# A change to a kernel

A Trainium2 kernel in Tile. Each change is traced through the code before it is run; then its result is given, and at the end why.

## The inputs

From the reference program:

~~~python
D_MODEL = 1024
BATCH = 1
SEQ = 512
DEPTH = 2
GRID_W = 64
CTX_LEN = 256
N_Q_HEADS = 8
N_KV_HEADS = 2
GQA_GROUP = N_Q_HEADS // N_KV_HEADS
HEAD_DIM = 128
ATTN_WIDTH = N_Q_HEADS * HEAD_DIM
KV_WIDTH = N_KV_HEADS * HEAD_DIM
ROPE_THETA = 10000.0
ROPE_FREQS = HEAD_DIM // 4
Q_BLOCK = 128
ATTN_SCALE = 1.0 / math.sqrt(HEAD_DIM)
GMLP_WIDTH = D_MODEL
GMLP_GROUPS = 4
GMLP_GROUP_DIM = GMLP_WIDTH // GMLP_GROUPS
CHUNK = 128
CONV_WIDTH = D_MODEL
CONV_KERNEL = 31
CONV_PAD = CONV_KERNEL // 2
N_BRANCHES = 3
D_FF = 4 * D_MODEL
EPS = 1e-6
Q_OFF = 0
K_OFF = Q_OFF + ATTN_WIDTH
V_OFF = K_OFF + KV_WIDTH
GU_OFF = V_OFF + KV_WIDTH
GV_OFF = GU_OFF + GMLP_WIDTH
CG_OFF = GV_OFF + GMLP_WIDTH
GATE_OFF = CG_OFF + 2 * CONV_WIDTH
IN_COLS = GATE_OFF + N_BRANCHES * D_MODEL
DEPTH_2 = 1
HEAD_DIM_2 = 64
GDN_HEADS = 6
GDN_CONV = 4
GDN_CHUNK = 64
GDN_WIDTH = GDN_HEADS * HEAD_DIM_2
NSA_HEADS = 6
NSA_KV_HEADS = 2
NSA_GROUP = NSA_HEADS // NSA_KV_HEADS
CMP_LEN = 32
WINDOW = 512
def setup_inputs(seed=0):
    out = dict(first_inputs(seed))
    for name, value in second_inputs(seed + 1).items():
        if name != "x":
            out[name + "_2"] = value
    return out
def setup_inputs(seed=0):
    import zlib
    import numpy as np
    out = dict(_drawn_inputs(seed))
    spreads = {}
    factors = {'ctx': 4.208,
     'q_norm_g': 8.0,
     'k_norm_g': 8.0,
     'conv_b': 7.147,
     'conv_norm_b': 8.0,
     'norm_mix_2': 5.479,
     'gdn_norm_2': 8.0,
     'nsa_q_norm_2': 8.0,
     'nsa_k_norm_2': 8.0,
     'cmp_pos_2': 6.276,
     'norm_ffn_2': 4.411}
    for name, (base, spread) in spreads.items():
        noise = np.random.default_rng([zlib.crc32(name.encode()), seed]).standard_normal(out[name].shape)
        drawn = base * np.exp(spread * noise) if base else spread * noise
        out[name] = __import__('jax').numpy.asarray(drawn.astype(out[name].dtype))
    for name, factor in factors.items():
        out[name] = (out[name] * factor).astype(out[name].dtype)
    return out
~~~

## The kernel

This version passes the check below. Parts that the changes do not touch are left out, as marked.

~~~python
import math
from contextlib import ExitStack
import numpy as np
import concourse.bass as bass
import concourse.tile as tile
from concourse import mybir
F32 = mybir.dt.float32
F32R = mybir.dt.float32r
AF = mybir.ActivationFunctionType
ALU = mybir.AluOpType
AX = mybir.AxisListType.X
PSUM = bass.MemoryType.PSUM
DRAM = bass.MemoryType.DRAM
P = 128
D = 1024
KT = 8
S = 512
NCTX = 256
EPS = 1e-6
CW = 256
Q0, K0, V0, GU0, GV0, CG0, CG1, GA0, GG0, GC0 = (
    0, 1024, 1280, 1536, 2560, 3584, 4608, 5632, 6656, 7680)
PC_MIXPRE, PC_MIXPOST, PC_FFPRE, PC_FFPOST, PC_CB, PC_CNG, PC_CNB, PC_GN = range(0, 64, 8)
# ... lines 24 to 29 left out
class FM:
    def __init__(self, b, n, T, dt, name, new=None):
        self.b, self.n, self.T, self.dt, self.name = b, n, T, dt, name
        self.new = new or b.t
        self.per = S // T
        self.tiles = {}
    def k(self, i):
        t = i // self.per
        if t not in self.tiles:
            self.tiles[t] = self.new(f"{self.name}{t}", self.dt)
        o = (i % self.per) * self.T
        return self.tiles[t][:, o:o + self.T]
class Cols:
    def __init__(self, fm, c0, c1):
        self.fm, self.c0, self.c1, self.T = fm, c0, c1, c1 - c0
    def k(self, i):
        return self.fm.k(i)[:, self.c0:self.c1]
class Tiles:
    def __init__(self, tiles):
        self.tiles, self.T = tiles, S
    def k(self, i):
        return self.tiles[i]
HALVES = ((0, 256), (256, 512))
NB = {"n": 5, "e": 2, "wr": 4, "wh": 4, "wl": 4, "gl": 3, "sm": 32, "t": 51}
class Parts:
    def __init__(self, b, n, T, dt, name, new=None):
        self.T = T
        self.parts = [FM(b, n, 256, dt, f"{name}{i}", new) for i in range(T // 256)]
    def cut(self, c0, c1):
        return [(self.parts[a // 256], a, a + 256) for a in range(c0, c1, 256)]
class Stream:
    def __init__(self, name, T, ctx):
        self.name, self.T, self.nt, self.ctx = name, T, T // P, ctx
        self.halves = HALVES if T == S else ((0, T),)
def advance(g, n=1):
    for _ in range(n):
# ... lines 66 to 68 left out
def interleave(a, b, na, nb):
    la = lb = True
    while la or lb:
        la = la and advance(a, na)
        lb = lb and advance(b, nb)
class Builder:
    def __init__(self, es, tc, I):
# ... lines 76 to 81 stand in the diff
        self.sp = ent(tc.tile_pool(name="sp", bufs=4))
        self.tp = ent(tc.tile_pool(name="tp", bufs=NB["t"]))
        self.dp = ent(tc.tile_pool(name="dp", bufs=1, space=DRAM))
        self.bg = []
        self.bg_rate = 0.0
        self.bg_acc = 0.0
        self.in_bg = False
    def nm(self, name):
        self.uid += 1
        return f"{name}_{self.uid}"
    def fy(self, name, dt=F32):
        return self.xp.tile([P, S], dt, tag="fy", bufs=self.nfy, name=self.nm(name))
    def t(self, name, dt=F32):
        return self.tp.tile([P, S], dt, tag="t", name=self.nm(name))
    def n(self, name, T=S, dt=F32):
        return self.sp.tile([P, S], dt, tag="n", bufs=NB["n"], name=self.nm(name))[:, 0:T]
    def e(self, name, T=S, dt=F32):
        return self.sp.tile([P, S], dt, tag="e", bufs=NB["e"], name=self.nm(name))[:, 0:T]
    def psum(self, name="g"):
        return self.ps.tile([P, 512], F32, tag="g", bufs=4, name=self.nm(name))
    def psum2(self, name="s"):
        if self.ps_y:
            return self.ps.tile([P, 512], F32, tag="y", bufs=4, name=self.nm(name))
        return self.ps.tile([P, 1024], F32, tag="s2", bufs=2, name=self.nm(name))
    def small(self, n, name="sm"):
        return self.sp.tile([P, 24], F32, tag="sm", bufs=NB["sm"], name=self.nm(name))[:, 0:n]
    def tick(self, w=1.0):
        if self.in_bg:
            return
        self.bg_acc += self.bg_rate * w
        while self.bg and self.bg_acc >= 1.0:
            self.bg_acc -= 1.0
            self.run_bg()
    def run_bg(self):
        self.in_bg = True
        self.bg.pop(0)()
        self.in_bg = False
    def flush_bg(self):
        while self.bg:
            self.run_bg()
        self.bg_acc = 0.0
    def keeping(self, load, passes=2, num=KT):
        kept = {}
        def run(number):
            n = NB["wh"] if number < passes - 1 else 0
            ks = list(range(num))[::-1] if number % 2 else list(range(num))
            for i, k in enumerate(ks):
                W = kept.pop(k, None)
                if W is None:
                    W = load(k)
                if i >= num - n:
                    kept[k] = W
# ... lines 134 to 141 stand in the diff
        lo = self.wp.tile([P, KT * P], F32R, tag="wl", bufs=NB["wl"], name=self.nm("wl"))[:, 0:n]
        nc.scalar.copy(hi, raw)
# ... lines 144 to 149 stand in the diff
        raw = self.wp.tile([P, KT * P], F32, tag="wr", bufs=NB["wr"], name=self.nm("wr"))
        nc.sync.dma_start(raw, ap)
        for u in range(2):
            hi, lo = self.t("wth", F32R), self.t("wtl", F32R)
            self.split(raw[:, u * S:(u + 1) * S], hi, lo)
            r += [[w[:, k * P:(k + 1) * P] for w in (hi, lo)] for k in range(4)]
        return r
    def mm3(self, ps, a, b, start, stop):
        mm = self.nc.tensor.matmul
        mm(ps, a[0], b[0], start=start, stop=False)
        mm(ps, a[0], b[1], start=False, stop=False)
        mm(ps, a[1], b[0], start=False, stop=stop)
    def gemm(self, ps, W, act, n=P, ks=range(KT), first=0, last=KT - 1):
# ... lines 163 to 172 stand in the diff
        for k in range(KT):
            self.mm3(ps, [x.k(k)[:, j * P:(j + 1) * P] for x in act], W[k], k == 0, k == KT - 1)
    def split(self, src, hi, lo):
        self.nc.scalar.copy(hi, src)
        self.nc.vector.tensor_sub(lo, src, hi.bitcast(F32))
    def colsum(self, acc, T, ps=None):
        ps = self.psum2("cs") if ps is None else ps
        for j in range(T // P):
            self.nc.tensor.matmul(ps[:, j:j + 1], acc[:, j * P:(j + 1) * P], self.ones, start=True, stop=True)
        return ps[:, :T // P]
    def rsqrt(self, ss, n, scale, post=None, rows=P):
        nc = self.nc
        v = self.small(n)[0:rows]
        nc.vector.tensor_scalar(v, ss, scale, EPS, op0=ALU.mult, op1=ALU.add)
        r = self.small(n)[0:rows]
        nc.gpsimd.tensor_tensor(r, v, self.mhalf[0:rows].to_broadcast([rows, n]), ALU.pow)
        if post is not None:
            r2 = self.small(n)[0:rows]
            nc.vector.tensor_scalar(r2, r, post, None, op0=ALU.mult)
            return r2
        return r
    def bcast(self, col, T, ps=None):
        ps = self.psum2("bc") if ps is None else ps
        for j in range(T // P):
            self.nc.tensor.transpose(ps[:, j * P:(j + 1) * P],
                                     col[:, j:j + 1].to_broadcast([P, P]), self.ident)
        return ps[:, :T]
    def add_sq(self, acc, src, k, tile, eng=None):
        nc = self.nc
        if k == 0:
            nc.scalar.activation(acc, src, AF.Square)
        else:
            sq = tile("sq", acc.shape[1])
            nc.scalar.activation(sq, src, AF.Square)
            (eng or nc.gpsimd).tensor_tensor(acc, acc, sq, ALU.add)
    def row_scale(self, acc, T):
        return self.rsqrt(self.colsum(acc, T), T // P, 1.0 / D)
    def norm_apply(self, x, T, bc, A, B, hi, lo, ks=range(KT)):
        nc = self.nc
        for k in ks:
            u = self.n("u", T)
            nc.vector.tensor_mul(u, x.k(k), bc)
            f = self.n("f", T)
            if B is None:
                nc.scalar.activation(hi.k(k), u, AF.Copy, scale=A[:, k:k + 1])
                nc.gpsimd.tensor_scalar(f, u, A[:, k:k + 1], 1.0, op0=ALU.mult, op1=ALU.mult)
            else:
                nc.scalar.activation(hi.k(k), u, AF.Identity, scale=A[:, k:k + 1], bias=B[:, k:k + 1])
                nc.gpsimd.tensor_scalar(f, u, A[:, k:k + 1], B[:, k:k + 1], op0=ALU.mult, op1=ALU.add)
            nc.vector.tensor_tensor(lo.k(k), f, hi.k(k).bitcast(F32), ALU.subtract)
    def new_act(self, T, name, n=KT):
        return [FM(self, n, T, F32R, name + "h"), FM(self, n, T, F32R, name + "l")]
    def load_x(self, dram, T, name):
        x = FM(self, KT, T, F32, name)
        per = S // T
        for k in range(0, KT, per):
            x.k(k)
            self.nc.sync.dma_start(x.tiles[k // per], dram[:, k * T:(k + per) * T])
        return x
    def load_half(self, x, dram, i):
        T = dram.shape[1] // KT
        src = dram.rearrange("p (k t) -> p k t", t=T)
        for k in range(0, KT, 2):
            x.k(k)
            self.nc.sync.dma_start(x.tiles[k // 2].rearrange("p (k t) -> p k t", t=256),
                                   src[:, k:k + 2, i * 256:i * 256 + 256])
    def store_half(self, x, dram, i):
        T = dram.shape[1] // KT
        dst = dram.rearrange("p (k t) -> p k t", t=T)
        for k, t in x.tiles.items():
            self.nc.sync.dma_start(dst[:, 2 * k:2 * k + 2, i * 256:i * 256 + 256],
                                   t.rearrange("p (k t) -> p k t", t=256))
    def store_x(self, x, dram):
        for i, t in x.tiles.items():
            self.nc.sync.dma_start(dram[:, i * S:(i + 1) * S], t)
    def setup(self):
        nc, I = self.nc, self.I
# ... lines 250 to 258 left out
    def setup_layers(self, pool):
        nc, I = self.nc, self.I
# ... lines 261 to 263 left out
        sc = pool.tile([P, 2 * KT], F32, name="scc")
        nc.scalar.activation(sc, self.cc, AF.Silu)
        self.st = pool.tile([P, KT, 32], F32, name="adast")
# ... lines 267 to 269 left out
        for l in range(2):
# ... lines 271 to 273 left out
            self.mod.append(pool.tile([P, 12, 2, 4], F32, name=f"mod{l}"))
    def setup_rope(self):
        nc, I, pool = self.nc, self.I, self.lp
# ... lines 277 to 281 left out
        nc, I, pool = self.nc, self.I, self.xp
# ... lines 283 to 289 left out
    def ada_jobs(self, l, c0, c1):
        nc = self.nc
        jobs = []
# ... lines 293 to 296 left out
            raw = self.wp.tile([P, KT * P], F32, tag="wr", bufs=NB["wr"], name=self.nm("wr"))
# ... lines 298 to 307 left out
        def end(c):
# ... lines 309 to 318 left out
            del v[c]
        for c in range(c0, c1):
            for g in range(4):
                jobs.append(lambda c=c, g=g: chunk(c, g))
                if g == 1 and c > c0:
                    jobs.append(lambda c=c: end(c - 1))
            jobs.append(lambda c=c: row(c))
        return jobs + [lambda: None, lambda: end(c1 - 1)]
    def vec(self, l, i, s):
        return self.mod[l][:, 2 * i:2 * i + 2, s, :]
    def fold(self, l, s, i, pc, plus_one, name):
        nc = self.nc
        r = self.lp.tile([P, KT], F32, tag=f"fold{s}_{i}", bufs=2, name=self.nm(name))
        g = self.pcol[l][:, pc:pc + KT].rearrange("p (a b) -> p a b", b=4)
        nc.vector.scalar_tensor_tensor(r.rearrange("p (a b) -> p a b", b=4), self.vec(l, i, s),
                                       1.0 if plus_one else 0.0, g, op0=ALU.add, op1=ALU.mult)
        return r
    def shift(self, l, s, i, name):
        r = self.lp.tile([P, KT], F32, tag=f"shift{s}_{i}", bufs=2, name=self.nm(name))
# ... lines 338 to 346 stand in the diff
        nc.scalar.activation(a, ps, AF.Copy, scale=g)
        r = self.n("rr", T)
        nc.scalar.activation(r[0:64], ps[64:128], AF.Copy, scale=g[64:128])
        nc.scalar.activation(r[64:128], ps[0:64], AF.Copy, scale=g[0:64])
        nc.vector.tensor_mul(a, a, self.cos[:, t0:t0 + T])
# ... lines 352 to 390 stand in the diff
        W = len(kvs) * 256
        nk = W // P
        vt = [[v.k(j) for v in V] for (K, V) in kvs for j in range(2)]
        qs, work = {}, {}
        def project(hd, part):
            if part == 0:
                qs[hd] = [self.psum("q")[:, :T], self.win(l, Q0 + hd * P)]
                self.gemm(*qs[hd], h, ks=range(0, 4))
                return
            ps, w = qs[hd]
            self.gemm(ps, w, h, ks=range(4, 8))
            sq = self.n("hsq", T)
            nc.scalar.activation(sq, ps, AF.Square)
            if st.ctx:
                a = self.n("qa", T)
                nc.scalar.activation(a, ps, AF.Copy, scale=g)
            else:
                a = self.rope(ps, T, 0, g)
            q = [self.t("qh", F32R)[:, :T], self.t("ql", F32R)[:, :T]]
            self.split(a, *q)
            qs[hd] = [q, sq]
        def stats(hd):
            q, sq = qs[hd]
            ss = self.colsum(sq, T, self.psum("cs"))
            qs[hd] = [q, self.rsqrt(ss, st.nt, 1.0 / P, post=1.0 / math.sqrt(P))]
# ... lines 416 to 448 left out
        def values(hd, qp):
            PT = work.pop((hd, qp))
            kv = hd // 4
# ... lines 452 to 461 left out
        for t in range(first, n + lv):
# ... lines 463 to 465 left out
            if nqp == 2:
                if 0 <= hd < 8:
                    project(hd, part)
                if part == 0 and 0 <= hd - 1 < 8:
                    stats(hd - 1)
            else:
                if 0 <= hd < 8:
                    project(hd, 0)
                    project(hd, 1)
                if 0 <= hd - 1 < 8:
                    stats(hd - 1)
            if 0 <= t - lv < n:
                values(*units[t - lv])
            if 0 <= t - lt < n:
# ... lines 480 to 485 stand in the diff
        for k in range(n):
            self.split(x.k(k), r[0].k(k), r[1].k(k))
        return r
    def branch(self, st, l, h, act, wname, gate0, merged, ahead, out=None):
        nc, T = self.nc, st.T
        sg = FM(self, KT, T, F32, "sg")
        def gate(k):
            pg = self.psum("pg")[:, :T]
            self.gemm(pg, self.win(l, gate0 + k * P), h)
            nc.scalar.activation(sg.k(k), pg, AF.Sigmoid)
            self.tick()
        for k in range(ahead):
            gate(k)
# ... lines 499 to 505 stand in the diff
                nc.vector.tensor_mul(sg.k(k), pb, sg.k(k))
                nc.gpsimd.tensor_tensor(merged.k(k), merged.k(k), sg.k(k), ALU.add)
            if out:
                self.split(merged.k(k), out[0].k(k), out[1].k(k))
            self.tick()
            if k + ahead < KT:
                gate(k + ahead)
    def gmlp(self, st, l, h):
        nc, T = self.nc, st.T
        gv = [[self.t("gv") for _ in range(2)] for _ in range(st.nt)]
        ss = [self.small(4) for _ in range(st.nt)]
        for c in range(4):
            W = self.win_tok(l, GV0 + c * CW)
            for j in range(st.nt):
                ps = self.psum("gv")[:, :CW]
                self.gemm_tok(ps, W, h, j)
                o = (c % 2) * CW
                dst = gv[j][c // 2][:, o:o + CW]
                nc.scalar.activation(dst, ps, AF.Gelu_apprx_tanh)
                junk = self.e("junk", CW)
                nc.scalar.activation(junk, dst, AF.Square, accum_out=ss[j][:, c:c + 1])
                self.tick(0.5)
        for j in range(st.nt):
            s1 = self.small(1)
            nc.vector.tensor_reduce(s1, ss[j], AX, ALU.add)
            rs = self.rsqrt(s1, 1, 1.0 / D)
# ... lines 532 to 534 left out
        pend = None
# ... lines 536 to 549 left out
        for k in range(KT):
# ... lines 551 to 556 left out
            pend = (k, u)
        finish(*pend)
        return act
    def conv_jobs(self, st, l, h, Y):
        nc, T = self.nc, st.T
        pc = self.pcol[l]
        jobs = []
# ... lines 564 to 594 left out
    def conv_act_jobs(self, st, l, Y, act):
        nc, T = self.nc, st.T
# ... lines 597 to 606 left out
            nc.vector.tensor_scalar(mu, self.colsum(v["ss"], T), 1.0 / D, None, op0=ALU.mult)
            v["mu"] = mu
        def square():
            bc = self.bcast(v["mu"], T)
# ... lines 611 to 615 left out
        def scale():
            v["rs"] = self.row_scale(v["acc"], T)
        def bcast():
            v["bc"] = self.bcast(v["rs"], T)
        def apply(k):
            nc.vector.tensor_mul(Y.k(k), Y.k(k), v["bc"])
# ... lines 622 to 630 left out
    def acc(self, T, name="acc"):
        return self.sp.tile([P, 256], F32, tag="acc", bufs=4, name=self.nm(name))[:, 0:T]
    def norm_jobs(self, x, T, rs, A, B, hv):
        v = {}
        def step(k):
            if k == 0:
                v["bc"] = self.bcast(rs() if callable(rs) else rs, T)
            self.norm_apply(x, T, v["bc"], A, B, *hv, ks=(k,))
        return [lambda k=k: step(k) for k in range(KT)]
    def chain_jobs(self, y, T, acc, G, x, A, B, hv, done=None):
        nc = self.nc
        v = {}
        def a():
            v["r"] = self.row_scale(acc(), T)
        def b():
            bc = self.bcast(v["r"], T)
            v["acc"] = self.acc(T, "xacc")
            for k in range(KT):
                u = self.n("ru", T)
                nc.vector.tensor_mul(u, y.k(k), bc)
                nc.vector.scalar_tensor_tensor(x.k(k), u, G[:, k:k + 1], x.k(k), op0=ALU.mult, op1=ALU.add)
                self.add_sq(v["acc"], x.k(k), k, self.n, nc.vector if k == KT - 1 else None)
        def c():
            v["r"] = self.row_scale(v["acc"], T)
        def d():
            self.norm_apply(x, T, self.bcast(v["r"], T), A, B, *hv)
            if done:
                done()
        nop = lambda: None
        return [a, b, nop, nop, nop, c, d]
    def spread(self, jobs, units):
# ... lines 662 to 674 stand in the diff
            self.spread(conv, 45.0)
            merged = FM(self, KT, T, F32, "m" + st.name)
            act = self.new_act(T, "os")
            for k in range(KT):
                self.split(O.k(k), act[0].k(k), act[1].k(k))
            del O
            self.branch(st, l, h, lambda: act, "w_attn_o", GA0, merged, 4)
            self.setup_gmlp(l)
            act = self.gmlp(st, l, h)
            self.branch(st, l, h, lambda: act, "w_gmlp_o", GG0, merged, 2)
            self.flush_bg()
        act = self.new_act(T, "c")
        self.spread(self.conv_act_jobs(st, l, Y, act), None)
        self.run_bg()
        out = self.new_act(T, "m" + st.name)
        def rest():
            self.spread(jobs(), 7.0 if st.ctx else None)
            return act
        self.branch(st, l, h, rest, "w_conv_o", GC0, merged, KT, out)
        self.flush_bg()
        return out
    def ff(self, sts, hs, w1, w2, pre, tail, after, jobs=()):
# ... lines 697 to 707 left out
        def up(k, W, si, c0, c1):
            T, q, k = c1 - c0, k // KT, k % KT
            ps = self.psum("f1")[:, :T]
            self.gemm(ps, W, [Cols(x, c0, c1) for x in hs[si]])
            r = self.e("relu", T)
            nc.scalar.activation(r, ps, AF.Relu)
            cut = (lambda x: [(x, c0, c1)]) if q < 3 else (lambda x: x.cut(c0, c1))
            parts = list(zip(*(cut(x) for x in hidden(q)[si])))
            for (hi, a, b), _ in parts:
                o = slice(a, b) if q < 3 else slice(0, 256)
                nc.scalar.activation(hi.k(k)[:, o], r[:, a - c0:b - c0], AF.Square)
            nc.gpsimd.tensor_tensor(r, r, r, ALU.mult)
            for (hi, a, b), (lo, _, _) in parts:
                o = slice(a, b) if q < 3 else slice(0, 256)
                nc.vector.tensor_tensor(lo.k(k)[:, o], r[:, a - c0:b - c0], hi.k(k)[:, o].bitcast(F32), ALU.subtract)
        def down(q, hid, k, W, si, c0, c1, acc=None, first=False):
            T = c1 - c0
            ps = self.psum("f2")[:, :T]
            seg = (lambda x: Cols(x, c0, c1)) if q < 3 else (lambda x: x.parts[c0 // 256])
            if q:
                self.gemm(ps, W, [seg(x) for x in hid[si]])
            else:
                self.gemm(ps, W, [seg(x) for x in hid[si]], ks=range(KT)[::-1], first=KT - 1, last=0)
            for y, a, b in ys[si].cut(c0, c1):
                p = ps[:, a - c0:b - c0]
                if q == 0:
                    nc.scalar.copy(y.k(k), p)
                else:
                    nc.vector.tensor_add(y.k(k), p, y.k(k))
                if acc is not None:
                    self.add_sq(acc, y.k(k), not first, self.e)
# ... lines 739 to 750 stand in the diff
        def last(passes):
            load = self.keeping(lambda k: self.wload(w2(k, 3)), len(passes))
            for n, (si, a, b) in enumerate(passes):
                acc = self.acc(b - a, "facc")
                for i, (k, W) in enumerate(load(n)):
                    down(3, hids[3], k, W, si, a, b, acc, i == 0)
                    self.tick()
                self.spread(tail(si, a, b, ys[si].parts[a // 256], lambda acc=acc: acc), None)
        for q in range(4):
            for si in [list(range(len(sts)))] if q < 3 else [[s] for s in range(len(sts))][::-1]:
                for k in range(KT + extra if q < 2 else q * KT, (q + 1) * KT):
                    W = self.wload(w1(k))
                    for s in si:
                        up(k, W, s, 0, sts[s].T)
                    self.tick()
                if q == 3 and si != [0]:
                    last([(si[0], 0, sts[si[0]].T)])
            if q < 3:
                hid = hids.pop(q)
                for k in range(KT):
                    W = self.wload(w2(k, q))
                    for si, st in enumerate(sts):
                        down(q, hid, k, W, si, 0, st.T)
                    self.tick()
                del hid
        self.flush_bg()
        last([(0, *c) for c in HALVES])
        del hids[3]
        after()
        self.flush_bg()
    def first_block(self):
# ... lines 782 to 792 stand in the diff
            for k in range(KT):
                self.add_sq(acc, x.k(k), k, self.n, nc.vector)
            r = self.row_scale(acc, T)
# ... lines 796 to 857 stand in the diff
                acc = self.acc(256, "wacc")
                for n, (k, W) in enumerate(load(i)):
                    ps = self.psum("wo")[:, :256]
                    self.gemm(ps, W, [Cols(m, c0, c1) for m in mg])
                    nc.scalar.copy(y.k(k), ps)
                    self.add_sq(acc, y.k(k), n, self.e)
                    self.tick()
                pre = self.chain_jobs(y, 256, lambda acc=acc: acc, G1[0], x, A2[0], B2[0],
                                      [Cols(z, c0, c1) for z in h2[0]],
                                      lambda x=x, i=i: self.store_half(x, dst, i))
# ... lines 868 to 873 stand in the diff
                s, i = sts[si].ctx, c0 // 256
                x = FM(self, KT, 256, F32, f"xn{s}{i}")
                if s:
                    self.load_half(x, dram["c1"], 0)
                else:
                    self.load_half(x, dram[f"x{2 * l + 1}"], i)
                if s not in h:
                    h[s] = self.new_act(sts[si].T, "hb" if last else "hn")
                hv = [Cols(z, c0, c1) for z in h[s]]
                if last:
                    return self.chain_jobs(y, T, acc, G2[s], x, self.nm2, None, hv,
                                           lambda: self.store_half(x, dram["x4"], i))
                An, Bn = self.fold(1, s, 1, PC_MIXPRE, True, "A"), self.shift(1, s, 0, "B")
                return self.chain_jobs(y, T, acc, G2[s], x, An, Bn, hv,
                                       None if s else lambda: self.store_half(x, dram["x2"], i))
            def after():
                if last:
                    self.project_pre(h[0])
                    return
# ... lines 893 to 899 stand in the diff
            del h2
            if not last:
                kvs = [kvs[0], kvs[1], kvs["c"]]
        return h[0], dram["x4"]
    def setup2(self):
        nc, I, pool = self.nc, self.I, self.bp
# ... lines 906 to 940 left out
        nc.scalar.activation(y, ps, AF.Copy, scale=col(3))
# ... lines 942 to 951 left out
        for hd in range(2):
# ... lines 953 to 959 left out
    def nsa_q(self, ps, t):
        nc = self.nc
        sq = self.n("nsq")
# ... lines 963 to 970 left out
    def nsa_q_stats(self, t):
        nc = self.nc
        tp = self.psum2("nqt")
        sq = self.nsq.pop(t)
# ... lines 975 to 1039 left out
    def project_pre(self, h):
        I = self.I
# ... lines 1042 to 1045 left out
        for c0, c1 in HALVES:
# ... lines 1047 to 1059 left out
    def project_first(self, h):
        I = self.I
# ... lines 1062 to 1071 left out
        nc, I = self.nc, self.I
# ... lines 1073 to 1095 left out
    def k_tok(self, h):
# ... lines 1097 to 1100 left out
        W = [[w[:, k * n:(k + 1) * n] for w in Wc] for Wc in self.Wk for k in range(Wc[0].shape[1] // n)]
        for j in range(4):
# ... lines 1103 to 1105 left out
            sq = self.e("ksq", CW)
            nc.scalar.activation(sq, ps[:, :CW], AF.Square)
            ss = self.small(4)
# ... lines 1109 to 1112 left out
    def kv_tok(self, h):
# ... lines 1114 to 1116 left out
        W = self.wload_tok(self.I["w_in2t"])
        for j in range(4):
# ... lines 1119 to 1121 left out
            if j % 2:
# ... lines 1123 to 1126 left out
                nc.scalar.activation(self.ksx[:, 32:] if x == 0 else self.kwf, tp, AF.Copy,
                                     scale=self.c["c2"][:, 37 + x:38 + x])
                yield
    def compress(self, i):
# ... lines 1131 to 1135 left out
        for hd in range(2):
# ... lines 1137 to 1145 left out
                raw = self.wp.tile([P, KT * P], F32, tag="wr", bufs=NB["wr"], name=self.nm("cw1"))
# ... lines 1147 to 1155 left out
        tp = self.psum2("hidT")
# ... lines 1157 to 1162 left out
        for hd in range(2):
# ... lines 1164 to 1170 left out
        sq = self.n("csq")[0:31, 0:P]
        nc.scalar.activation(sq, po, AF.Square)
        ss = self.small(2)[0:31]
# ... lines 1174 to 1178 left out
        tp = self.psum2("kcT")[:, 0:31]
        nc.tensor.transpose(tp, kc, self.ident[0:31, 0:31])
        nc.scalar.activation(self.ksx[:, 0:31], tp, AF.Copy, scale=c["c2"][:, 39:40])
    def gdn_prep(self):
# ... lines 1183 to 1189 left out
        def rows(p):
            tps = {}
            for what in "kqv":
# ... lines 1193 to 1201 left out
                sq = self.n("gsq")
                nc.scalar.activation(sq, tp, AF.Square)
                ss = self.small(8)
# ... lines 1205 to 1268 left out
    def gdn_inverse(self):
# ... lines 1270 to 1281 left out
        def mm4(ps, a, b):
            for x in range(4):
                xs = slice(x * P, (x + 1) * P)
# ... lines 1285 to 1361 left out
    def gdn_scan(self):
        nc, c = self.nc, self.c
        h64 = lambda a: a.rearrange("p (a b) -> p a b", b=64)
        bc = lambda a: a.unsqueeze(2).to_broadcast([a.shape[0], a.shape[1], 64])
# ... lines 1366 to 1370 left out
        state = lambda: self.bp.tile([P, 384], F32, tag="S", bufs=3, name=self.nm("S"))
        St = state()
        nc.gpsimd.memset(St, 0.0)
        oT, late = {}, {}
        def out1(j, po):
            o = oT[j] = self.t("oT")[:, 0:384]
            nc.vector.tensor_mul(h64(o), h64(po[:, 0:384]), bc(self.rq[:, j, :]))
            sq = self.n("osq", 384)
            nc.scalar.activation(sq, o, AF.Square)
            ss = self.small(6)
# ... lines 1381 to 1426 left out
    def out2(self, k, src):
        hi, lo = self.t("y2h", F32R), self.t("y2l", F32R)
        self.split(src, hi, lo)
        self.y2[0][k], self.y2[1][k] = hi, lo
    def nsa(self):
# ... lines 1432 to 1437 left out
        def scores(n, i):
# ... lines 1439 to 1445 left out
            if i == 0:
# ... lines 1447 to 1451 left out
                sc, sk, sw = s[:, 0:32], s[:, 32:160], s[:, 160:288]
            else:
# ... lines 1454 to 1457 left out
                sc, sk, sw = s[:, 0:32] if o else None, s[:, o:o + w], s2[:, 0:w]
# ... lines 1459 to 1569 left out
    def second_block(self, h, xin, out):
        nc, I = self.nc, self.I
        sx = Stream("x", S, 0)
        xd = self.dp.tile([P, KT * S], F32, name="x5")
        self.y2 = [{}, {}]
        with self.tc.tile_pool(name="bp", bufs=1) as self.bp:
# ... lines 1576 to 1581 left out
        h2 = self.new_act(S, "h4")
        pre = []
        load = self.keeping(lambda k: self.wload(I["w_out2"][k, 0]))
        for i, (c0, c1) in enumerate(HALVES):
# ... lines 1586 to 1595 left out
            def scale(acc=acc, v=v):
# ... lines 1597 to 1601 left out
            pre = [scale, apply]
# ... lines 1603 to 1614 left out
        with self.tc.tile_pool(name="ff2", bufs=1) as self.xp:
            self.ff([sx], [h2], lambda n: I["w_ff1_2"][n, 0], lambda n, q: I["w_ff2_2"][n, q], pre, tail,
                    lambda: None)
def build(tc, I, out):
    with ExitStack() as es:
        b = Builder(es, tc, I)
        b.setup()
        with tc.tile_pool(name="lp", bufs=1) as lp:
            b.ps_y = False
            with tc.tile_pool(name="ps", bufs=4, space=PSUM) as b.ps:
# ... lines 1625 to 1627 left out
        with tc.tile_pool(name="ps2", bufs=4, space=PSUM) as b.ps:
# ... lines 1629 to 1645 left out
    T, N = x.shape
# ... lines 1647 to 1655 left out
def layout(i):
# ... lines 1657 to 1678 left out
    qkv, z, ba, q, kv, gate, u = np.split(w, [1152, 1536, 1548, 1932, 2700, 2718], axis=1)
# ... lines 1680 to 1707 left out
    same = (a[:, None] // 64) == (a[None] // 64)
# ... lines 1709 to 1712 left out
    sc = (a % 64)[:, None] - np.arange(64)[None]
# ... lines 1714 to 1729 left out
    for g, wd in enumerate((2, 4, 8, 16)):
# ... lines 1731 to 1747 left out
~~~

## The check

Each version is built for the chip and then run in the instruction-level simulator with its race detector on. The run must end, and the outputs must be finite and agree with the reference within bounds. A version can fail by a data race, a semaphore race, a deadlock, NaN or inf, wrong values, a read of memory that it has not written, or a refusal by the build. The simulator fills memory that was never written with NaN and refuses most reads of bytes that still belong to an earlier tile. Tile gives a tile its slot at its first write; tiles of one tag take their slots in the order in which the code first writes them, while other ready work may be reordered; a deadlock over slots is found when the kernel is built.

## Change 1, to the kernel above

~~~diff
--- before.py
+++ after.py
@@ -76,6 +76,7 @@
         self.tc, self.nc, self.I = tc, tc.nc, I
         self.uid = 0
         self.wcount = self.pool_share = 0
+        self.wmode, self.wd = None, {}
         ent = es.enter_context
         self.cp = ent(tc.tile_pool(name="cp", bufs=1))
         self.wp = ent(tc.tile_pool(name="wp", bufs=2))
@@ -134,8 +135,16 @@
                 yield k, W
                 del W
         return run
-    def wload(self, ap, n=KT * P):
+    def wload(self, ap, n=KT * P, key=None):
         nc = self.nc
+        if key and self.wmode == "load":
+            self.wcount += 1
+            r = []
+            for u, tag in enumerate(("wr", "wr") if self.wcount % 3 == 0 else ("wh", "wl")):
+                w = self.wp.tile([P, KT * P], F32R, tag=tag, bufs=NB[tag], name=self.nm(tag))[:, 0:n]
+                nc.sync.dma_start(w.bitcast(F32), self.wd[key][u][:, 0:n])
+                r.append(w)
+            return r
         raw = self.wp.tile([P, KT * P], F32, tag="wr", bufs=NB["wr"], name=self.nm("wr"))[:, 0:n]
         nc.sync.dma_start(raw, ap)
         hi = self.wp.tile([P, KT * P], F32R, tag="wh", bufs=NB["wh"], name=self.nm("wh"))[:, 0:n]
@@ -144,6 +153,10 @@
         self.wcount += 1
         eng = nc.gpsimd if self.pool_share and self.wcount % self.pool_share == 0 else nc.vector
         eng.tensor_tensor(lo, raw, hi.bitcast(F32), ALU.subtract)
+        if key and self.wmode == "store" and key not in self.wd:
+            self.wd[key] = [self.dp.tile([P, KT * P], F32, name=self.nm("wd")) for _ in range(2)]
+            for w, d in zip((hi, lo), self.wd[key]):
+                nc.sync.dma_start(d[:, 0:n], w.bitcast(F32))
         return hi, lo
     def wload_t(self, ap):
         nc, r = self.nc, []
@@ -163,10 +176,10 @@
         for k in ks:
             w = W[k] if len(W) == KT else [w[:, k * n:(k + 1) * n] for w in W]
             self.mm3(ps, w, [x.k(k) for x in act], k == first, k == last)
-    def wload_tok(self, ap):
+    def wload_tok(self, ap, key=None):
         r = []
         for u in range(2):
-            W = self.wload(ap[u])
+            W = self.wload(ap[u], key=key and key + (u,))
             r += [[w[:, k * CW:(k + 1) * CW] for w in W] for k in range(4)]
         return r
     def gemm_tok(self, ps, W, act, j):
@@ -338,9 +351,9 @@
         self.nc.vector.tensor_copy(r.rearrange("p (a b) -> p a b", b=4), self.vec(l, i, s))
         return r
     def win(self, l, c0):
-        return self.wload(self.I["w_in"][l, c0 // P, 0])
+        return self.wload(self.I["w_in"][l, c0 // P, 0], key=("w_in", l, c0))
     def win_tok(self, l, c0):
-        return self.wload_tok(self.I["w_in_t"][l, (c0 - GV0) // CW if c0 >= GV0 else 4])
+        return self.wload_tok(self.I["w_in_t"][l, (c0 - GV0) // CW if c0 >= GV0 else 4], ("w_in_t", l, c0))
     def rope(self, ps, T, t0, g):
         nc = self.nc
         a = self.n("ra", T)
@@ -352,39 +365,50 @@
         nc.gpsimd.tensor_tensor(r, r, self.sin[:, t0:t0 + T], ALU.mult)
         nc.vector.tensor_add(a, a, r)
         return a
-    def kv(self, st, l, h, c0, c1):
-        nc, T = self.nc, c1 - c0
-        hv = [Cols(x, c0, c1) for x in h]
+    def kv(self, l, parts):
+        nc = self.nc
         g = self.pcol[l][:, PC_KN:PC_KN + 1]
-        K, V = self.new_act(T, "k" + st.name, 2), self.new_act(256, "v" + st.name, T // P)
-        pend = []
+        r, pend = [], []
+        hv = [[Cols(x, c0, c1) for x in h] for _, h, c0, c1 in parts]
+        for i, (st, h, c0, c1) in enumerate(parts):
+            T = c1 - c0
+            r.append([(self.new_act(256, "k" + st.name, 2), self.new_act(256, "v" + st.name, 2))
+                      for _ in range(T // 256)])
+        Wk = [None, None]
         for m in range(2):
-            ps = self.psum("k")[:, :T]
-            self.gemm(ps, self.win(l, K0 + m * P), hv)
-            sq = self.n("ksq", T)
-            nc.scalar.activation(sq, ps, AF.Square)
-            if st.ctx:
-                a = self.n("ka", T)
-                nc.scalar.activation(a, ps, AF.Copy, scale=g)
-            else:
-                a = self.rope(ps, T, c0, g)
-            pend.append((a, sq))
-            self.tick()
+            Wk[m] = self.win(l, K0 + m * P)
+            for i, (st, h, c0, c1) in enumerate(parts):
+                T = c1 - c0
+                ps = self.psum("k")[:, :T]
+                self.gemm(ps, Wk[m], hv[i])
+                sq = self.n("ksq", T)
+                nc.scalar.activation(sq, ps, AF.Square)
+                if st.ctx:
+                    a = self.n("ka", T)
+                    nc.scalar.activation(a, ps, AF.Copy, scale=g)
+                else:
+                    a = self.rope(ps, T, c0, g)
+                pend.append((i, m, T, a, sq))
+                self.tick()
         W = self.win_tok(l, V0)
-        for j in range(T // P):
-            ps = self.psum("v")[:, :CW]
-            self.gemm_tok(ps, W, hv, j)
-            self.split(ps, V[0].k(j), V[1].k(j))
-            if j == 0:
-                ss = [self.colsum(sq, T) for _, sq in pend]
-                rs = [self.rsqrt(x, T // P, 1.0 / P) for x in ss]
-            self.tick()
-        for m, (a, sq) in enumerate(pend):
-            bc = self.bcast(rs[m], T)
+        ss = None
+        for i, (st, h, c0, c1) in enumerate(parts):
+            for j in range((c1 - c0) // P):
+                ps = self.psum("v")[:, :CW]
+                self.gemm_tok(ps, W, hv[i], j)
+                V = r[i][j // 2][1]
+                self.split(ps, V[0].k(j % 2), V[1].k(j % 2))
+                if ss is None:
+                    ss = [self.colsum(sq, T) for _, _, T, _, sq in pend]
+                    rs = [self.rsqrt(x, p[2] // P, 1.0 / P) for x, p in zip(ss, pend)]
+                self.tick()
+        for x, (i, m, T, a, sq) in zip(rs, pend):
+            bc = self.bcast(x, T)
             nc.vector.tensor_mul(a, a, bc)
-            self.split(a, K[0].k(m), K[1].k(m))
-        return K, V
-    def attention(self, st, l, h, kvs, fill=()):
+            for u, (K, _) in enumerate(r[i]):
+                self.split(a[:, u * 256:u * 256 + 256], K[0].k(m), K[1].k(m))
+        return [kv for x in r for kv in x]
+    def attention(self, st, l, h, kvs, fill=(), beside=()):
         nc, T, nqp = self.nc, st.T, st.nt // 2
         g = self.pcol[l][:, PC_QN:PC_QN + 1]
         O = FM(self, KT, T, F32, "o" + st.name)
@@ -480,6 +504,10 @@
                 turn(*units[t - lt])
             if t in (-1, 0) and fill:
                 fill.pop(0)()
+            if beside:
+                beside.pop(0)()
+        for j in beside:
+            j()
         return O
     def split_fm(self, x, n, T, name):
         r = self.new_act(T, name, n)
@@ -499,7 +527,7 @@
         act = act()
         for k in range(KT):
             pb = self.psum("pb")[:, :T]
-            self.gemm(pb, self.wload(self.I[wname][l, k, 0]), act)
+            self.gemm(pb, self.wload(self.I[wname][l, k, 0], key=(wname, l, k)), act)
             if wname == "w_attn_o":
                 nc.vector.tensor_mul(merged.k(k), pb, sg.k(k))
             else:
@@ -662,13 +690,13 @@
         self.flush_bg()
         self.bg = list(jobs)
         self.bg_rate = len(self.bg) / units + 1e-6 if units else 1.0
-    def mixer(self, st, l, h, kvs, early=(), jobs=lambda: ()):
+    def mixer(self, st, l, h, kvs, early=(), jobs=lambda: (), beside=()):
         nc, T = self.nc, st.T
         with self.tc.tile_pool(name=f"mx{st.name}{l}", bufs=1) as self.xp:
             Y = FM(self, KT, T, F32, "y" + st.name)
             conv = self.conv_jobs(st, l, h, Y)
             fill, conv = conv[:2], conv[2:]
-            O = self.attention(st, l, h, kvs, fill)
+            O = self.attention(st, l, h, kvs, fill, beside)
             n = len(conv) // (len(early) + 1)
             for i, j in enumerate(early):
                 conv.insert((n + 1) * (i + 1) - 1, j)
@@ -739,12 +767,9 @@
         extra = len(sts) == 1
         self.spread(pre, None)
         load = self.keeping(lambda k: self.wload(w1(k)), num=KT + extra)
-        for n, (c0, c1) in enumerate(HALVES):
+        for n, (si, c0, c1) in enumerate([(0, *c) for c in HALVES] if extra else [(0, 0, S), (1, 0, NCTX)]):
             for k, W in load(n):
-                for si in range(1, len(sts)):
-                    if not n:
-                        up(k, W, si, 0, sts[si].T)
-                up(k, W, 0, c0, c1)
+                up(k, W, si, c0, c1)
                 self.tick()
             if n == 0:
                 self.spread(jobs, 45.0)
@@ -782,11 +807,11 @@
         nc, I = self.nc, self.I
         sx, sc = Stream("x", S, 0), Stream("c", NCTX, 1)
         dram = {n: self.dp.tile([P, KT * (S if n[0] == "x" else NCTX)], F32, name=n)
-                for n in ("x1", "x2", "x3", "x4", "c1", "yc")}
+                for n in ("x1", "x2", "x3", "x4", "c1")}
         jobs = self.ada_jobs(0, 0, 4)
         for j in jobs[:-1]:
             j()
-        ci = self.load_x(I["ctxT"], NCTX, "ci")
+        ci, xi = self.load_x(I["ctxT"], NCTX, "ci"), self.load_x(I["xT"], S, "xi")
         rs = {}
         def stats(s, x, T):
             acc = self.n("acc", T)
@@ -796,62 +821,42 @@
             rs[s] = self.lp.tile([P, T // P], F32, name=f"rs{s}")
             nc.vector.tensor_copy(rs[s], r)
         stats(1, ci, NCTX)
+        stats(0, xi, S)
         jobs[-1]()
         self.setup_rope()
         h, kvs = {}, []
         for l in range(2):
             last = l == 1
-            A = [self.fold(l, s, 1, PC_MIXPRE, True, "A") for s in range(2)]
-            B = [self.shift(l, s, 0, "B") for s in range(2)]
             if not last:
-                h[1] = self.new_act(NCTX, "hc")
+                A = [self.fold(l, s, 1, PC_MIXPRE, True, "A") for s in range(2)]
+                B = [self.shift(l, s, 0, "B") for s in range(2)]
+                h[1], h[0] = self.new_act(NCTX, "hc"), self.new_act(S, "hx")
                 self.norm_apply(ci, NCTX, self.bcast(rs[1], NCTX), A[1], B[1], *h[1])
-                del ci
-                kvc = self.kv(sc, l, h[1], 0, NCTX)
-                self.pool_share = 2
-                xs = {}
-                def more():
-                    xs["x"] = self.load_x(I["xT"], S, "xi")
-                    return [lambda: stats(0, xs["x"], S)]
-                mg = self.mixer(sc, l, h[1], [kvc], jobs=more)
-                xi = xs.pop("x")
-                self.pool_share = 0
-                h[0] = self.new_act(S, "hx")
-                self.spread(self.norm_jobs(xi, S, rs[0], A[0], B[0], h[0]), 7.0)
-                y = FM(self, KT, NCTX, F32, "yc")
-                self.run_bg()
-                for k in range(KT):
-                    ps = self.psum("woc")[:, :NCTX]
-                    self.gemm(ps, self.wload(I["w_out"][l, k, 0]), mg)
-                    nc.scalar.copy(y.k(k), ps)
-                    self.tick()
-                self.flush_bg()
-                self.store_x(y, dram["yc"])
-                del xi, y
-                kvs = [self.kv(sx, l, h[0], *c) for c in HALVES] + [kvc]
+                self.norm_apply(xi, S, self.bcast(rs[0], S), A[0], B[0], *h[0])
+                del ci, xi
+                kvc, = self.kv(l, [(sc, h[1], 0, NCTX)])
+                hd = [self.dp.tile([P, KT * NCTX], F32, name=f"hc{i}") for i in range(2)]
+                for x, d in zip(h.pop(1), hd):
+                    for i, t in x.tiles.items():
+                        nc.sync.dma_start(d[:, i * S:(i + 1) * S], t.bitcast(F32))
+                del x, t
+                kvs = self.kv(l, [(sx, h[0], 0, S)]) + [kvc]
+                self.wmode = "store"
             late = {}
             h2, sts = [], [sx]
-            def context():
+            def folds():
                 late["G1"] = [self.fold(l, s, 2, PC_MIXPOST, False, "G1") for s in range(2)]
                 late["A2"] = [self.fold(l, s, 4, PC_FFPRE, True, "A2") for s in range(2)]
                 late["B2"] = [self.shift(l, s, 3, "B2") for s in range(2)]
                 late["G2"] = [self.fold(l, s, 5, PC_FFPOST, False, "G2") for s in range(2)]
-                if last:
-                    return ()
-                y, x = self.load_x(dram["yc"], NCTX, "yc"), self.load_x(I["ctxT"], NCTX, "xc")
-                acc = self.acc(NCTX, "cacc")
-                for k in range(KT):
-                    self.add_sq(acc, y.k(k), k, self.n)
-                h2.append(self.new_act(NCTX, "hc2"))
-                sts.append(sc)
-                return self.chain_jobs(y, NCTX, lambda: acc, late["G1"][1], x, late["A2"][1], late["B2"][1],
-                                       h2[0], lambda: self.store_x(x, dram["c1"]))
-            mg = self.mixer(sx, l, h[0], kvs, self.ada_jobs(0, 4, 12) if not last else (), context)
+                return ()
+            mg = self.mixer(sx, l, h[0], kvs, self.ada_jobs(0, 4, 12) if not last else (), folds)
+            h.pop(0)
             G1, A2, B2, G2 = (late[n] for n in ("G1", "A2", "B2", "G2"))
             h2.insert(0, self.new_act(S, "hx2"))
             src, dst = (I["xT"] if l == 0 else dram["x2"]), dram[f"x{2 * l + 1}"]
             pre = []
-            load = self.keeping(lambda k: self.wload(I["w_out"][l, k, 0]))
+            load = self.keeping(lambda k: self.wload(I["w_out"][l, k, 0], key=("w_out", l, k)))
             for i, (c0, c1) in enumerate(HALVES):
                 x, y = FM(self, KT, 256, F32, f"xm{i}"), FM(self, KT, 256, F32, f"yx{i}")
                 self.load_half(x, src, i)
@@ -868,6 +873,30 @@
                 if i == 0:
                     self.spread(pre, None)
             del x, y, mg
+            if not last:
+                self.wmode = "load"
+                sts.append(sc)
+                h[1] = [FM(self, KT, NCTX, F32R, f"hc{p}") for p in "hl"]
+                for x, d in zip(h[1], hd):
+                    for i in range(4):
+                        x.k(2 * i)
+                        nc.sync.dma_start(x.tiles[i].bitcast(F32), d[:, i * S:(i + 1) * S])
+                del x
+                self.bg = []
+                mg = self.mixer(sc, l, h[1], [kvc], beside=list(pre))
+                del h[1], kvc
+                x, y = self.load_x(I["ctxT"], NCTX, "xc"), FM(self, KT, NCTX, F32, "yc")
+                acc = self.acc(NCTX, "cacc")
+                for k in range(KT):
+                    ps = self.psum("woc")[:, :NCTX]
+                    self.gemm(ps, self.wload(I["w_out"][l, k, 0], key=("w_out", l, k)), mg)
+                    nc.scalar.copy(y.k(k), ps)
+                    self.add_sq(acc, y.k(k), k, self.e)
+                h2.append(self.new_act(NCTX, "hc2"))
+                pre = self.chain_jobs(y, NCTX, lambda acc=acc: acc, G1[1], x, A2[1], B2[1], h2[1],
+                                      lambda x=x: self.store_x(x, dram["c1"]))
+                del x, y, mg
+                self.wmode = None
             h, kvs, xn = {}, {}, {}
             def tail(si, c0, c1, y, acc):
                 T = c1 - c0
@@ -893,7 +922,7 @@
                 for key, st, c in (("c", sc, (0, NCTX)), (0, sx, HALVES[0]), (1, sx, HALVES[1])):
                     if key == 1:
                         self.flush_bg()
-                    kvs[key] = self.kv(st, 1, h[st.ctx], *c)
+                    kvs[key], = self.kv(1, [(st, h[st.ctx], *c)])
             with self.tc.tile_pool(name=f"ff{l}", bufs=1) as self.xp:
                 self.ff(sts, h2, lambda n: I["w_ff1"][l, n, 0], lambda n, q: I["w_ff2"][l, n, q], pre, tail, after,
                         self.ada_jobs(1, 0, 12) if not last else ())
~~~

### Trace

1. Hunks in order.
- `__init__`: adds `wmode` and `wd`.
- `wload`: a key. Mode "load" reads two F32R tiles from DRAM under tags wr,wr or wh,wl. Mode "store" writes hi and lo to new DRAM tiles of `dp`.
- `wload_tok`, `win`, `win_tok`, `branch`: pass keys.
- `kv`: takes a list of parts, T up to 512, and returns pairs of width 256. Tags n, g, s2, wr, wh, wl, sm, t.
- `attention`, `mixer`: gain `beside`.
- `ff`: with two streams the first pass is x over 512 columns, the second is context.
- `first_block`: x stats moved up, `hc` spilled to `hd`, context mixer moved after the x mixer and output projection, `yc` dropped.

2. `kv` shapes. For the x call `parts` is `[(sx, h[0], 0, S)]`, T=512, so `r[0]` has 2 pairs, each K and V with n=2, T=256: one tile per hi and lo, 4 per pair. Trip j=0 writes `r[0][0][1]` k(0), j=1 k(1), j=2 `r[0][1][1]` k(0), j=3 k(1). `a[:, u * 256:u * 256 + 256]` fills K at u=0 and u=1 for m=0 and m=1. All four key blocks and both heads are written. The context call has T=256 and one pair, so `kvc, =` and `kvs[key], =` unpack exactly one. `kvs` becomes x0, x1, context, the old order.

3. Does tag n (5) survive `kv`? m=0 takes sq, ra, rr, and rr dies within rope; m=1 takes sq, ra, rr. Held: 4 plus rr, which is 5. Each call has one part, so `pend` never exceeds 2. `ss` holds two s2 tiles with bufs=2, and each is read by its rsqrt before `bcast` asks for another. The K product is 512 fp32 columns, one 2 KiB bank, as the Trainium skill's PSUM page allows. `bcast` at T=512 fills four 128-column blocks of one bank.

4. Do `Wk` and W overrun wh and wl (4 each)? Wk takes 2 and `win_tok` 2 more: 4. In `after()` the name `W` of `ff` is still bound, a fifth name. In the passing `ff` the same name stays bound while `keeping` retains 4, so 5 names stood against 4 slots there; names alone do not hold slots. By accesses, `Wk[m]` is last read in its own inner loop, so at most 4 are live.

5. Store and load keys. `self.wmode = "store"` is set after both `kv` calls, before `self.mixer(sx, ...)`. Stored are `("w_in", 0, c0)` for Q and the gates, `("w_in_t", 0, c0, u)` for GV, and `(wname, 0, k)`. `w_out` is stored in pass 0 for all 8 k; in pass 1 `key not in self.wd` skips. The context mixer runs the same `mixer` with l=0, so it asks for the same c0 values; K0 and V0 are not asked for. The conv and GU loads lie in lines left out, but both streams pass through them. l=1 has `wmode = None`.

6. Are the DRAM tiles distinct with bufs=1? `name=self.nm("wd")` gives unique names. The passing `dram` comprehension already makes six tiles from distinct names in this pool. About 96 keys of 1 MiB is small against HBM. Writes go to `d[:, 0:n]` and reads come from `self.wd[key][u][:, 0:n]`, both through Tile's tracked tiles, so read follows write by semaphore. The DMA page warns that two DMAs on one queue are not ordered by themselves; the tracked dependency supplies the wait.

7. dtype of the DMAs. `w.bitcast(F32)` on both sides makes fp32 to fp32. The DMA page warns that a float32r destination always casts and that a cast needs GpSimd; the bitcast avoids it on sync. Does the builder want an fp32r matmul operand to be written as fp32r? The Trainium skill does not say. The bytes are already the rounded hi and lo, so values are equal.

8. wr in load mode. Every third load takes two wr slots out of 4. Two consecutive loads (`win_tok`) take at most one such pair, so 2 wr, 1 wh, 1 wl. The context mixer has `early=()`, so no ada job competes.

9. Spill of `hc`. `h.pop(1)` gives hi and lo FMs with 4 tiles each; `d[:, i * S:(i + 1) * S]` covers 4×512 = 2048 = KT*NCTX columns. The reload touches `x.k(2 * i)`, so tiles 0 to 3 are created and filled. Every byte is written before reading.

10. t slots (51). Start: ci 4, xi 8, hc 8, hx 16 = 36. After `del` and the spill: hx 16, kv 12 = 28 into the x mixer, as before. During projection half 1 at job d: mg 16, x0 4, x1 4, y1 4, hx2 16, kvc 4 = 48; the old version had hc2 8 in place of kvc 4. Context mixer start: hx2 16, x1 4, y1 4, hc 8, kvc 4 = 36; O and Y add at most 8, leaving 7, and y1 dies after job b, x1 after d. Branch: hx2 16, hc 8, Y 4, act 8, merged 4, sg 4 = 44. gmlp: 16+8+4+4+gv 4+act 8 = 44. Last branch: the gates finish with hc before `out` is written; 16+8+4+4+8 = 40. Projection: 16+xc 4+yc 4+mg 8+hc2 8 = 40. These fit.

11. `beside`. After half 1, the 7 jobs of half 0 have run over 8 ticks, so `self.bg = []` drops nothing. `pre` is then the chain of half 1. `beside.pop(0)()` once per t, with `for j in beside: j()` as remainder: all 7 run, in order. Job b uses n for u and sq while attention holds one `hsq` across the boundary; 5 suffice. Its s2 tile is transient; whether scores keep both s2 slots over a boundary is in lines left out. Its `dst` is unchanged within l=0, and x and i are bound as defaults.

12. `ff` order. At l=0 pass 0 reads h2[0] over 0:512; half 0 was written in the projection loop, half 1 in `beside`. `pre` is now the context chain, 7 jobs over 8 ticks of pass 0, and `spread(jobs, 45.0)` flushes the rest, so hc2 is complete before pass 1 reads it. Pass 1 runs k backwards with the kept weights. At l=1 `extra` is true and the list is the old HALVES.

13. Moved reads. `jobs[-1]()` still precedes the folds. `folds` runs in `rest()`, after the early ada jobs are flushed, so mod rows 4 to 11 exist. `G1[1]`, `A2[1]`, `B2[1]` come from `late`. At l=1, A and B are unneeded because `tail` makes An and Bn. `dram["c1"]` is stored in the context chain before `load_half` reads it. `yc` has no reader left.

14. Weighing. No fault is established. The riskiest new access is the reload of split weights and `hc` through DRAM; it closes on the matching slices of `self.wd[key][u][:, 0:n]` and of `d`, with tracked tiles. What remains open is a builder rule about fp32r operands filled by DMA (a refusal) and s2 crowding by `beside` (a deadlock), in that order. The forecast is a pass.

Verdict before the run: it passes the check (chance of passing: 73 in 100).

### Result

The version deadlocked.

~~~text
DeadlockException: Deadlock detected!
Tile sg2_1182_5560 (needed by I-5561, InstActivation from kernel.py::523) is waiting for a slot of tag 't' of pool 'tp' (bufs=51); all of that tag's slots are held by gh0_1039_4813, gh1_1052_4879, gh2_1064_4936, gh3_1077_4997, gh4_1089_5058, gh5_1116_5198, gh6_1128_5259, gh7_1133_5282, gl0_1040_4814, gl1_1053_4880, gl2_1065_4937, gl3_1078_4998, gl4_1090_5059, gl5_1117_5199, gl6_1129_5260, gl7_1134_5283, hxh0_95_414, hxh1_99_422, hxh2_103_430, hxh3_107_438, hxh4_111_446, hxh5_115_454, hxh6_119_462, hxh7_123_470, hxl0_96_417, hxl1_100_425, hxl2_104_433, hxl3_108_441, hxl4_112_449, hxl5_116_457,  [cut]
Tile adat_1214_5755 (needed by I-5756, InstMatmult from kernel.py::324) is waiting for a slot of tag 'g' of pool 'ps' (bufs=4); all of that tag's slots are held by pb_1200_5668, pg_1176_5525, pg_1191_5619, pg_1207_5717.
Tile wh_1248_5966 (needed by I-5968, InstTensorCopy from kernel.py::152) is waiting for a slot of tag 'wh' of pool 'wp' (bufs=4); all of that tag's slots are held by wh_1218_5773, wh_1226_5827, wh_1234_5871, wh_1240_5914.
Tile wr_1273_6128 (needed by I-6129, InstDMACopy from kernel.py::149) is waiting for a slot of tag 'wr' of pool 'wp' (bufs=4); all of that tag's slots are held by wr_1247_5964, wr_1253_6008, wr_1260_6045, wr_1266_6082.
If the tiles on a line above must be live at the same time, raise bufs= for their tag or give some of them another tag.
  line 1772, in kernel: with tile.TileContext(nc, schedule_with_timeline_sim=True) as tc:
~~~

## Trying a fix

The message's first line has sg2 waiting for tag 't' (bufs=51); its holder list is cut, but shows 16 gh/gl tiles and the start of hxh/hxl. That is `branch` "w_gmlp_o" of the layer 0 x mixer: `h` 16, `act` 16, `merged` 8, and with `ahead` 2 up to 3 of `sg`, make 43; a full `Y` adds 8, exactly 51. The change moves the context mixer after this one, so `kvc`, previously last read in x attention, keeps K hi, K lo, V hi, V lo: 4 more, up to 55. Step 10 never totals this phase. Those slots free only after the context attention, which comes later; the g, wh and wr lines likely follow from the stall. A repair can end `kvc`'s tiles at x attention, so spill and reload them as `hc` is; 4 more t slots would cost SBUF space.

~~~diff
--- before.py
+++ after.py
@@ -836,4 +836,7 @@
                 del ci, xi
                 kvc, = self.kv(l, [(sc, h[1], 0, NCTX)])
+                kd = self.dp.tile([P, 4 * S], F32, name="kvcd")
+                for i, x in enumerate(kvc[0] + kvc[1]):
+                    nc.sync.dma_start(kd[:, i * S:(i + 1) * S], x.tiles[0].bitcast(F32))
                 hd = [self.dp.tile([P, KT * NCTX], F32, name=f"hc{i}") for i in range(2)]
                 for x, d in zip(h.pop(1), hd):
@@ -884,4 +887,9 @@
                 del x
                 self.bg = []
+                kvc = (self.new_act(256, "kc", 2), self.new_act(256, "vc", 2))
+                for i, x in enumerate(kvc[0] + kvc[1]):
+                    x.k(0)
+                    nc.sync.dma_start(x.tiles[0].bitcast(F32), kd[:, i * S:(i + 1) * S])
+                del x
                 mg = self.mixer(sc, l, h[1], [kvc], beside=list(pre))
                 del h[1], kvc
~~~

The x mixer's peak returns to 51, since the first `kvc` tiles end at x attention. Each of the four FMs has one fully written 512-column tile, so the DRAM copy of 4 * S columns is complete. The reload brings the context start back to 36, as step 10 counts. The risk left is a second fault that this deadlock hid: s2 slots or t slots in the context attention beside the chain jobs, parts of which are left out. A pass is somewhat likelier than not. Chance of passing: 66 in 100.

The patched version passed the check.

The run confirms that ending the first `kvc` tiles at x attention removes the deadlock, and that the reload fits the context mixer beside the chain jobs; the patched version was not run on a chip. It cures the fault and keeps every part of the change, at the price of four more stores and four reloads through DRAM. That `Y` can be full by this branch rests on the left-out body of `conv_jobs`. The printed holder list is cut before any `kvc` tile shows; that they are among the holders is read from the code and borne out by the patched run.

## Why change 1 failed

A slot of tag `t` stays held until the last access to its tile, whatever Python names remain. The patched version bears this out: `kvs` still names the first `kvc` tiles through the whole x mixer, and the build goes through. Before the change the context mixer ran first, so x attention was the last reader of `kvc` and its slots were free again before the wide branches of the x mixer.

On a chip. The build stops while the instructions are being ordered, so no program exists and nothing reaches a chip.

On a chip. The build stops while the instructions are being ordered, so no program exists and nothing reaches a chip.

The trace in hindsight. Step 10 went wrong. It wrote "hx 16, kv 12 = 28 into the x mixer, as before" and moved straight to the projection. The count at entry is unchanged, but the last reader is not. The step even listed "kvc 4" at the projection, a sign that those tiles cross the whole x mixer. It added up the branches only for the context stream, at half width.

The same step's projection count also went unresolved. Putting "hc2 8" for "kvc 4" in its 48 gives 52 for the passing kernel, so that tally counts tiles which are not all live together.

Step 14 named s2 crowding by `beside` as the deadlock risk. The message's first line names tag `t`, none of its lines names s2, and the patched version passed with `beside` as it was.

To carry over. When a change moves a tile's last reader past a large phase, add that tile to the slot peak inside the phase, with background-filled tiles counted, and not only to the totals at its entry and after it.
